# A change to a kernel

A Trainium2 kernel in raw Bass. Each change is traced through the code before it is run; then its result is given, and at the end why.

## The inputs

From the reference program:

~~~python
D_MODEL = 1024
BATCH = 1
SEQ = 256
DEPTH = 2
RNN_WIDTH = D_MODEL // 2
RNN_BLOCKS = 8
RNN_BLOCK = RNN_WIDTH // RNN_BLOCKS
CONV_WIDTH = 4
RGLRU_C = 8.0
ATTN_HEADS = 4
ATTN_HEAD_DIM = 64
ATTN_V_DIM = 2 * ATTN_HEAD_DIM
QK_WIDTH = ATTN_HEADS * 2 * ATTN_HEAD_DIM
ATTN_WIDTH = ATTN_HEADS * ATTN_V_DIM
ROPE_THETA = 10000.0
Q_BLOCK = 128
NEG_INF = -1e30
SSM_WIDTH = D_MODEL // 2
SSM_GROUP = 16
SSM_GROUPS = SSM_WIDTH // SSM_GROUP
SSM_STATE = 64
N_BRANCH = 3
IN_SPLITS = (RNN_WIDTH, 2 * RNN_WIDTH, 2 * RNN_WIDTH + QK_WIDTH, 2 * RNN_WIDTH + 2 * QK_WIDTH, 2 * RNN_WIDTH + 2 * QK_WIDTH + ATTN_WIDTH, 2 * RNN_WIDTH + 2 * QK_WIDTH + ATTN_WIDTH + SSM_WIDTH)
IN_COLS = IN_SPLITS[-1] + N_BRANCH * D_MODEL
N_GROUPS = 4
EXPERTS_PER_GROUP = 8
TOP_K_FINE = 2
EXPERT_FF = D_MODEL // 2
kernel_name = 'hybrid_rglru_diffattn_s5_hmoe'
~~~

The reference program's inputs, by name, type and shape:

~~~text
x: float32 [1, 256, 1024]
positions: int32 [1, 256]
mix_norm_g: float32 [2, 1024]
w_in: float32 [2, 1024, 6144]
conv_w: float32 [2, 4, 512]
conv_b: float32 [2, 512]
rg_wa: float32 [2, 8, 64, 64]
rg_ba: float32 [2, 512]
rg_wx: float32 [2, 8, 64, 64]
rg_bx: float32 [2, 512]
rg_lambda: float32 [2, 512]
lam_q1: float32 [2, 64]
lam_k1: float32 [2, 64]
lam_q2: float32 [2, 64]
lam_k2: float32 [2, 64]
subln_g: float32 [2, 128]
ssm_lambda_re: float32 [2, 32, 64]
ssm_lambda_im: float32 [2, 32, 64]
ssm_b_re: float32 [2, 32, 64, 16]
ssm_b_im: float32 [2, 32, 64, 16]
ssm_c_re: float32 [2, 32, 16, 64]
ssm_c_im: float32 [2, 32, 16, 64]
ssm_d: float32 [2, 32, 16]
ssm_log_dt: float32 [2, 32]
ssm_glu_w: float32 [2, 512, 512]
ssm_glu_b: float32 [2, 512]
proj_rnn: float32 [2, 512, 1024]
proj_attn: float32 [2, 512, 1024]
proj_ssm: float32 [2, 512, 1024]
w_out: float32 [2, 1024, 1024]
ffn_norm_g: float32 [2, 1024]
router_coarse_w: float32 [2, 1024, 4]
router_coarse_b: float32 [2, 4]
router_fine_w: float32 [2, 1024, 32]
router_fine_b: float32 [2, 32]
expert_w1: float32 [2, 4, 8, 1024, 512]
expert_w3: float32 [2, 4, 8, 1024, 512]
expert_w2: float32 [2, 4, 8, 512, 1024]
final_norm_g: float32 [1024]
~~~

## The kernel

This version passes the check below. Parts that the changes do not touch are left out, as marked.

~~~python
from contextlib import ExitStack
import concourse.bass as bass
from concourse import mybir
F32 = mybir.dt.float32
I32 = mybir.dt.int32
ALU = mybir.AluOpType
ACT = mybir.ActivationFunctionType
AX = mybir.AxisListType.X
ds = bass.ds
P = 128
DEPTH = 2
D = 1024
KD = D // P
SEQ = 256
TT = SEQ // P
W = 512
KW = W // P
GATE0 = 6 * W
HEADS = 4
HD = 64
HALF = HD // 2
JT = 16
NS = 64
GI = 16
NEXP = 32
PAIRS = NEXP // 2
SLOTS = 64
FF = 512
MAX_PASSES = SEQ // SLOTS
UNITS = 6
PAIR_UNITS = 12
UNIT = 2048
MIX_UNITS = 36
MIX_FILLS = MIX_UNITS // UNITS
C_ID, C_TRI, C_MASK, C_I64, C_I32, C_FREQ, C_LINIT, C_ONEM, C_I32M = 0, 128, 256, 384, 448, 480, 512, 514, 516
C_COLS = 548
R_DT, R_RE, R_IM, R_MIXG, R_FFNG, R_CW, R_CB, R_BA, R_BX, R_LAM, R_D, R_GLUB, R_SUB = (
    0, 16, 32, 48, 56, 64, 80, 84, 88, 92, 96, 100, 104)
R_ROWS = 105
LATE = 7
EARLY = 4 * (12 - LATE) - 15
PROJ_UNIT, GLU_UNIT, OUT_UNIT = (24, 28, 30), 26, 32
PARAM_ROWS = (
# ... lines 44 to 46 left out
N_ROWS = 1 + len(PARAM_ROWS)
N_PARAMS = 32
A_SMALL = 52, 136
BU_BANK = (4, 6, 4, 6, 4, 4, 4, 4)
MAGIC = 12582912.0
INV_2PI = 0.15915494309189535
PI = 3.141592502593994
PI_2A, PI_2B, PI_2C = 6.28125, 0.0019350051879882812, 3.0199159819567e-07
def mixer_units():
    units = []
    for c in (0, 5, 2, 3, 1, 4):
        units += [("in", c * W, kh) for kh in range(2)]
    for c in range(6):
        units += [("in", GATE0 + c * W, kh) for kh in range(2)]
    units += [("proj", 0, h) for h in range(2)]
    units += [("glu", 0, 0), ("glu", 1, 0)]
    units += [("proj", b, h) for b in (1, 2) for h in range(2)]
    units += [("out", h, kh) for h in range(2) for kh in range(2)]
    assert len(units) == MIX_UNITS
    return units
def hybrid_kernel(nc, a, consts, out):
    ctx = ExitStack()
    with ctx:
        def sb(name, shape, dt=F32):
            return ctx.enter_context(nc.sbuf_tensor(name, shape, dt))
        def sem(name):
            return ctx.enter_context(nc.semaphore(name))
        ring = sb("ring", [P, UNITS, UNIT])
        cst = sb("cst", [P, C_COLS])
# ... lines 76 to 103 left out
        wa = sb("wa", [P, KW, P])
        wx = sb("wx", [P, KW, P])
        bnat = sb("bnat", [P, 2, JT, 2 * GI])
        bmat = sb("bmat", [P, 2, KW, P])
        cdup = sb("cdup", [P, 2, KW, P])
# ... lines 109 to 112 left out
        rsn = sb("rsn", [P, TT, HALF])
        notreset = sb("notreset", [P, SEQ])
        small = sb("small", [P, 160])
# ... lines 116 to 119 left out
        passes = sb("passes", [P, 1], I32)
        passes_f = sb("passes_f", [P, 1])
        ones = sb("ones", [P, P])
        pos_i = sb("pos_i", [P, TT], I32)
        isreset = sb("isreset", [P, SEQ])
        ps = ctx.enter_context(nc.psum_tensor("ps", [P, 8, 512], F32))
# ... lines 126 to 128 left out
        rms_row = sb("rms_row", [P, SEQ])
        ident = cst[:, C_ID:C_ID + P]
        xe = work[:, 0, :].rearrange("p (k s) -> p k s", k=KD)
        ye = work[:, 1, :]
# ... lines 133 to 137 left out
        weighted = attn_o[:, :, P:2 * P]
        ring_ready = [sem(f"ring_ready{i}") for i in range(PAIR_UNITS)]
        unit_used = [sem(f"unit_used{i}") for i in range(PAIR_UNITS)]
        rows_ready, params_ready = sem("rows_ready"), sem("params_ready")
        arena_free = sem("arena_free")
        rotor_base, rotor_ready, rotor_used = sem("rotor_base"), sem("rotor_ready"), sem("rotor_used")
        pool_step = sem("pool_step")
        paced = sem("paced")
        start_ready = sem("start_ready")
        zeroed = sem("zeroed")
        out_ready = sem("out_ready")
        stored = sem("stored")
        layer_sems = []
        def lsem(name):
            s = sem(name)
            layer_sems.append(s)
            return s
        arrive = sem("arrive")
        release_pe, release_act = sem("release_pe"), sem("release_act")
        dve_step, act_step = lsem("dve_step"), lsem("act_step")
        dve_moe_step, act_moe_step = sem("dve_moe_step"), sem("act_moe_step")
        param_cols, col_copied = lsem("param_cols"), lsem("col_copied")
        raw_dt = lsem("raw_dt")
        b_turned, b_copied = lsem("b_turned"), lsem("b_copied")
        c_turned, c_copied = lsem("c_turned"), lsem("c_copied")
# ... lines 163 to 188 left out
        gather_done, xe_out, onehot_ready, weighted_ready = (
            sem("gather_done"), sem("xe_out"), sem("onehot_ready"), sem("weighted_ready"))
        ye_out = sem("ye_out")
        scat_done, scat_read = sem("scat_done"), sem("scat_read")
        rank_moved, layer_out, final_g_ready = sem("rank_moved"), sem("layer_out"), sem("final_g_ready")
        angle_ready, sine_ready = sem("angle_ready"), sem("sine_ready")
        final_in, final_out = sem("final_in"), sem("final_out")
        units = mixer_units()
        def unit(u):
            v = ring[:, u, :] if u < UNITS else arena[:, u - UNITS, :]
            return v.rearrange("p (k n) -> p k n", n=W)
        def mixer_fill(i, l, p0):
            return l * MIX_FILLS + p0 * PAIRS + i // UNITS
        def pair_fill(u, l, g):
            return (l + 1) * MIX_FILLS + g if u < UNITS else g
        def used_in_mixer(eng, i, l, p0):
            eng.wait_ge(unit_used[i % UNITS], mixer_fill(i, l, p0) + 2)
        def used_in_pair(eng, u, l, g):
            eng.wait_ge(unit_used[u], pair_fill(u, l, g) + 2)
        def doubling(eng, tc, tsn, n, power, t0, t1, j0, nj):
            er = pre[:, j0:j0 + nj, power, 0].unsqueeze(2).to_broadcast([P, nj, n])
            ei = pre[:, j0:j0 + nj, power, 1].unsqueeze(2).to_broadcast([P, nj, n])
            c, s = tc[:, :, 0:n], tsn[:, :, 0:n]
            yield eng.tensor_tensor(t0, c, er, ALU.mult)
            yield eng.tensor_tensor(t1, s, ei, ALU.mult)
            yield eng.tensor_tensor(tc[:, :, n:2 * n], t0, t1, ALU.subtract)
            yield eng.tensor_tensor(t0, c, ei, ALU.mult)
            yield eng.tensor_tensor(t1, s, er, ALU.mult)
            yield eng.tensor_tensor(tsn[:, :, n:2 * n], t0, t1, ALU.add)
        rotors = ((tcos[:, :, :], tsin[:, :, :]), tuple(stage[:, t, :].rearrange("p (j s) -> p j s", s=SEQ) for t in range(2)))
        block = ctx.enter_context(nc.Block())
        @block.gpsimd
        def _(pool):
            with pool.Fori(0, DEPTH) as l:
                steps = [0]
                def after(ins):
                    steps[0] += 1
                    ins.then_inc(pool_step, 1)
                    pool.wait_ge(pool_step, steps[0])
                pool.wait_ge(rotor_base, l + 1)
                for k in range(1, 4):
                    if k >= 2:
                        pool.wait_ge(rotor_used, l * 2 + k - 1)
                    pool.sem_inc(paced, 1)
                    tc, tsn = rotors[k % 2]
                    after(pool.tensor_copy(tc[:, :, 0:32], bcos[:, 4 * k:4 * k + 4, :]))
                    after(pool.tensor_copy(tsn[:, :, 0:32], bsin[:, 4 * k:4 * k + 4, :]))
                    for n in (5, 6, 7):
                        nj = min(4, SEQ >> n)
                        for j in range(0, 4, nj):
                            t0, t1 = (rotor_tmp[:, r, 0:nj << n].rearrange("p (j n) -> p j n", j=nj) for r in range(2))
                            for ins in doubling(pool, tc[:, j:j + nj], tsn[:, j:j + nj], 1 << n, n, t0, t1, 4 * k + j, nj):
                                after(ins)
                    pool.sem_inc(rotor_ready, 1)
                pool.sem_clear(pool_step)
        @block.sync
        def _(sp):
            w_in = a["w_in"].rearrange("l (kh k p) n -> l kh p k n", kh=2, p=P)
            w_out = a["w_out"].rearrange("l (kh k p) n -> l kh p k n", kh=2, p=P)
            proj = [a[n].rearrange("l (k p) n -> l p k n", p=P) for n in ("proj_rnn", "proj_attn", "proj_ssm")]
            glu = a["ssm_glu_w"].rearrange("l (h k p) n -> l h p k n", h=2, p=P)
            w1 = a["expert_w1"].rearrange("l g e (kh k p) f -> (l g e) kh p k f", kh=2, p=P)
            w3 = a["expert_w3"].rearrange("l g e (kh k p) f -> (l g e) kh p k f", kh=2, p=P)
            w2 = a["expert_w2"].rearrange("l g e (k p) n -> (l g e) p k n", p=P)
            def one(ap, l):
                v = ap[ds(l, 1)]
                names = " ".join("bcdef"[:len(v.shape) - 1])
                return v.rearrange(f"a {names} -> (a {names.split()[0]}) {' '.join(names.split()[1:])}")
            sp.dma_start(cst[:, :], consts).then_inc(start_ready, 16)
            sp.dma_start(x[:, :, :], a["x"].rearrange("b (t p) d -> (b p) t d", p=P)).then_inc(start_ready, 16)
            with nc.allow_non_contiguous_dma(reason="one position per partition"):
                sp.dma_start(pos_i[:, :], a["positions"].rearrange("b (t p) -> (b p) t", p=P)).then_inc(start_ready, 16)
            sp.dma_start(notreset[:, :].bitcast(I32), a["positions"].to_broadcast([P, SEQ])).then_inc(start_ready, 16)
            sp.wait_ge(zeroed, 1)
            with sp.Fori(0, DEPTH) as l:
                p0 = sp.value_load(passes[0:1, 0:1], min_val=0, max_val=MAX_PASSES * DEPTH)
                loads = [0]
                def load(dst, src):
                    loads[0] += 1
                    sp.dma_start(dst, src).then_inc(params_ready, 16)
                def rows(r, name, n):
                    v = a[name][ds(l, 1)]
                    names = "b c d"[:2 * len(v.shape) - 3]
                    sp.dma_start(raw[r:r + n, :], v.rearrange(f"a {names} -> (a {names})").rearrange("(n p) -> n p", p=P))\
                      .then_inc(rows_ready, 16)
                def fill(u, before, src, hold=False):
                    sp.wait_ge(unit_used[u], before + 1)
                    if hold:
                        sp.sem_inc(paced, 1)
                    src = src.rearrange("a p k n -> (a p) k n")
                    sp.dma_start(unit(u)[:, 0:src.shape[1], :], src).then_inc(ring_ready[u], 16)
                def mixer_units_from(first, end):
                    for i in range(first, end):
                        name, b, c = units[i]
                        if name == "in":
                            src = w_in[ds(l, 1), c, :, :, b:b + W]
                        elif name == "proj":
                            src = proj[b][ds(l, 1), :, :, c * W:(c + 1) * W]
                        elif name == "glu":
                            src = glu[ds(l, 1), b]
                        else:
                            src = w_out[ds(l, 1), c, :, :, b * W:(b + 1) * W]
                        fill(i % UNITS, mixer_fill(i, l, p0), src, hold=(i == 0))
                with nc.allow_non_contiguous_dma(reason="small parameters"):
                    sp.dma_start(ldt[:, :], a["ssm_log_dt"][ds(l, 1)].rearrange("a (j h) -> (a j) h", h=2)).then_inc(rows_ready, 16)
                    for row in PARAM_ROWS:
                        rows(*row)
                mixer_units_from(0, UNITS)
                with nc.allow_non_contiguous_dma(reason="small parameters"):
                    for n, name in enumerate(("ssm_b_re", "ssm_b_im")):
                        b = a[name][ds(l, 1)].rearrange("a (j h) n i -> (a h) n j i", h=2)
                        for h in range(2):
                            load(bnat[NS * h:NS * h + NS, n, :, GI * h:GI * h + GI], b[h])
                    for n, name in enumerate(("ssm_c_re", "ssm_c_im")):
                        c = a[name][ds(l, 1)].rearrange("a (k j h) i n -> (a j) h i k n", k=KW, h=2)
                        for j in range(4):
                            for h in range(2):
                                r = 32 * j + GI * h
                                load(cdup[r:r + GI, n, :, NS * h:NS * h + NS], c[j, h])
                    for t, name in ((wa, "rg_wa"), (wx, "rg_wx")):
                        g = a[name][ds(l, 1)].rearrange("a (k h) i j -> (a h) i k j", h=2)
                        for h in range(2):
                            load(t[64 * h:64 * h + 64, :, 64 * h:64 * h + 64], g[h])
                    for n, name in enumerate(("lam_q1", "lam_k1", "lam_q2", "lam_k2")):
                        load(lamv[:, n, :], a[name][ds(l, 1)].to_broadcast([P, HD]))
                    load(rbias[:, 0:4], a["router_coarse_b"][ds(l, 1)].to_broadcast([P, 4]))
                    load(rbias[:, 4:36], a["router_fine_b"][ds(l, 1)].to_broadcast([P, NEXP]))
                    load(rw[:, :, 0:4], a["router_coarse_w"][ds(l, 1)].rearrange("a (k p) n -> (a p) k n", p=P))
# ... lines 317 to 319 left out
                def fill_pair(p, i):
                    g = p * PAIRS + i
                    u = 0
                    for w in (w1, w3):
                        for kh in range(2):
                            for e in range(2):
                                if u == UNITS:
                                    sp.wait_ge(arena_free, l + 1)
                                    sp.sem_inc(paced, 1)
                                fill(u, pair_fill(u, l, g), w[ds(l * NEXP + i * 2 + e, 1), kh])
                                u += 1
                    for h in range(2):
                        for e in range(2):
                            fill(u, pair_fill(u, l, g), w2[ds(l * NEXP + i * 2 + e, 1), :, :, h * W:(h + 1) * W])
                            u += 1
                with sp.Fori(0, PAIRS) as i:
                    fill_pair(p0, i)
                sp.wait_ge(passes_sp, 1)
                sp.sem_clear(passes_sp)
                p1 = sp.value_load(passes[0:1, 0:1], min_val=0, max_val=MAX_PASSES * DEPTH)
                with sp.If(p0 + 1 < p1):
                    with sp.Fori(p0 + 1, p1) as p:
                        with sp.Fori(0, PAIRS) as i:
                            fill_pair(p, i)
            sp.wait_ge(layer_out, DEPTH)
            sp.dma_start(final_g, a["final_norm_g"].to_broadcast([P, D])).then_inc(final_g_ready, 16)
            sp.wait_ge(out_ready, 1)
            sp.dma_start(out.rearrange("b (t p) d -> (b p) t d", p=P), stage[:, :, :]).then_inc(stored, 16)
            sp.wait_ge(stored, 16)
        @block.tensor
        def _(pe):
            for u in range(PAIR_UNITS):
                pe.nop().then_inc(unit_used[u], 1)
            pe.wait_ge(start_ready, 64)
            pe.wait_ge(zeroed, 1)
            with pe.Fori(0, DEPTH) as l:
                p0 = pe.value_load(passes[0:1, 0:1], min_val=0, max_val=MAX_PASSES * DEPTH)
                pe.nop().then_inc(arrive, 1)
                pe.wait_ge(release_pe, 1)
                pe.sem_clear(release_pe)
                def turn_x(k0, k1):
                    for k in range(k0, k1):
                        for t in range(TT):
                            mm = pe.transpose(ps[:, k // 2, (k % 2) * SEQ + t * P:(k % 2) * SEQ + (t + 1) * P],
                                              x[:, t, k * P:(k + 1) * P], ident)
                    return mm
                def spread_rms(n):
                    pe.wait_ge(diag_ready, n)
                    pe.matmul(ps[:, 4, 0:SEQ], ones[:, :], attn_w[:, :], start=True, stop=True).then_inc(row_done, 1)
                turn_x(0, KD).then_inc(x_turned, 1)
                pe.wait_ge(raw_dt, 1)
                pe.transpose(ps[:, 6, 0:R_ROWS], raw[0:R_ROWS, :], ident[0:R_ROWS, 0:R_ROWS]).then_inc(param_cols, 1)
                spread_rms(1)
                def turn_bc():
                    pe.wait_ge(params_ready, (l + 1) * (16 * N_PARAMS))
                    for n in range(2):
                        for k in range(KW):
                            v = bnat[:, n, 4 * k:4 * k + 4, :].rearrange("p j c -> p (j c)")
                            mm = pe.transpose(ps[:, 4 + n, k * P:(k + 1) * P], v, ident)
                    mm.then_inc(b_turned, 1)
                    pe.wait_ge(col_copied, 1)
                    for n in range(2):
                        for k in range(KW):
                            mm = pe.transpose(ps[:, 6 + n, k * P:(k + 1) * P], cdup[:, n, k, :], ident)
                    mm.then_inc(c_turned, 1)
                def unit_ready(i):
                    pe.wait_ge(ring_ready[i % UNITS], (mixer_fill(i, l, p0) + 1) * 16)
                def in_part(c, kh, t):
                    i = 2 * c + kh
                    if t == 0:
                        if kh == 0 and c >= 2:
                            pe.wait_ge(chunk_out, c - 1)
                        unit_ready(i)
                    for k in range(4):
                        kk = 4 * kh + k
                        mm = pe.matmul(ps[:, 2 * (c % 2) + t, :], xT[:, kk, t * P:(t + 1) * P], unit(i % UNITS)[:, k, :],
                                       start=(kk == 0), stop=(kk == KD - 1))
                    if t == TT - 1:
                        mm.then_inc(unit_used[i % UNITS], 1)
                def in_half(c, kh):
                    for t in range(TT):
                        in_part(c, kh, t)
                def weights_first(bank, wt, m, k, yT, kk, last):
                    return pe.matmul(ps[:, bank + m // 2, (m % 2) * SEQ:(m % 2 + 1) * SEQ], wt[:, k, m * P:(m + 1) * P],
                                     yT[:, kk, :], start=(kk == 0), stop=(kk == last))
                def tile_T(c, m, bank):
                    for k in range(KD):
                        i = 2 * c + k // 4
                        mm = weights_first(bank, unit(i % UNITS), m, k % 4, xT, k, KD - 1)
                        if m == KW - 1 and k % 4 == 3:
                            mm.then_inc(unit_used[i % UNITS], 1)
                    return mm
                def in_half_T(c, h):
                    if h == 0:
                        if c >= 2:
                            pe.wait_ge(chunk_out, c - 1)
                        unit_ready(2 * c)
                        unit_ready(2 * c + 1)
                    for m in (2 * h, 2 * h + 1):
                        tile_T(c, m, 2 * (c % 2))
# ... lines 420 to 433 left out
                def turn_chunk(n):
                    if n == 0:
                        pe.wait_ge(rope_ready, 1)
                        pe.wait_ge(bu_read, 2)
                    else:
                        pe.wait_ge(turn_copied, n)
                    for k in range(KW):
                        for t in range(TT):
                            mm = pe.transpose(ps[:, 6 + k // 2, (k % 2) * SEQ + t * P:(k % 2) * SEQ + (t + 1) * P],
                                              qkv[:, t, n * W + k * P:n * W + (k + 1) * P], ident)
                    mm.then_inc(turned, 1)
                def rgate(n, wt):
                    if n == 0:
                        pe.wait_ge(conv_ready, 1)
                        pe.wait_ge(b_copied, 1)
                    else:
                        pe.wait_ge(c_copied, 1)
                    for k in range(KW):
                        mm = pe.matmul(ps[:, 4 + 2 * n + k // 2, (k % 2) * SEQ:(k % 2 + 1) * SEQ], wt[:, k, :],
                                       work[:, 0, k * SEQ:(k + 1) * SEQ], start=True, stop=True)
                    mm.then_inc(rgate_done, 1)
                def scores(n):
                    h, t = divmod(n, TT)
                    if n == 0:
                        pe.wait_ge(turn_copied, 2)
                        pe.wait_ge(bu_read, 4)
                    else:
                        pe.wait_ge(prob_in, n)
                    for c in range(2):
                        mm = pe.matmul(ps[:, 6 + c, 0:(t + 1) * P], qT[64 * c:64 * c + 64, h, t * P:(t + 1) * P],
                                       kT[64 * c:64 * c + 64, h, 0:(t + 1) * P], start=True, stop=True)
                    mm.then_inc(score_done, 1)
                def turn_w(n):
                    h, t = divmod(n, TT)
                    if n == 0:
                        pe.wait_ge(chunk_out, LATE)
                    pe.wait_ge(w_ready, n + 1)
                    for k in range(t + 1):
                        mm = pe.transpose(ps[:, 2, k * P:(k + 1) * P], attn_w[:, k * P:(k + 1) * P], ident)
                    mm.then_inc(wT_done, 1)
                def attend(n):
                    h, t = divmod(n, TT)
                    pe.wait_ge(wT_out, n + 1)
                    if n >= 1:
                        pe.wait_ge(o_out, n)
                    for k in range(t + 1):
                        mm = pe.matmul(ps[:, 3, 0:P], attn_wT[:, k, :], qkv[:, k, 2 * W + h * P:2 * W + (h + 1) * P],
                                       start=(k == 0), stop=(k == t))
                    mm.then_inc(o_done, 1)
# ... lines 483 to 500 left out
                def cy(k):
                    pe.wait_ge(s_ready, k + 1)
                    for q in range(4):
                        j = 4 * k + q
                        for n, (cm, w) in enumerate(((0, 0), (1, 1), (2, 2), (2, 3))):
                            mm = pe.matmul(ps[32 * q:32 * q + 32, 4, 0:SEQ], ccoef[:, cm, j, :],
                                           work[:, w, q * SEQ:(q + 1) * SEQ], start=(n == 0), stop=(n == 3))
                    mm.then_inc(y_done, 1)
# ... lines 509 to 590 left out
                def out_half(h, kh):
                    i = OUT_UNIT + 2 * h + kh
                    pe.wait_ge(proj_read, 5 + kh)
                    unit_ready(i)
                    wt = unit(i % UNITS)
                    for t in range(TT):
                        for k in range(4):
                            kk = 4 * kh + k
                            mm = pe.matmul(ps[:, 2 * h + t, :], xT[:, kk, t * P:(t + 1) * P], wt[:, k, :],
                                           start=(kk == 0), stop=(kk == KD - 1))
                    mm.then_inc(unit_used[i % UNITS], 1)
                def logits(h):
                    pe.wait_ge(xT_ready, 2 + h)
                    for t in range(TT):
                        for k in range(4 * h, 4 * h + 4):
                            mm = pe.matmul(ps[:, 6 + t, 0:36], xT[:, k, t * P:(t + 1) * P], rw[:, k, :],
                                           start=(k == 0), stop=(k == KD - 1))
                    return mm
# ... lines 609 to 624 left out
                pe.matmul(ps[:, 7, 64:96], ones[:, :], sel[:, 0, :], start=True, stop=False)
                pe.matmul(ps[:, 7, 64:96], ones[:, :], sel[:, 1, :], start=False, stop=True).then_inc(cum_done, 1)
                def gather(ready):
                    pe.wait_ge(onehot_ready, ready)
                    pe.wait_ge(xe_out, ready)
                    for k in range(KD):
                        for t in range(TT):
                            mm = pe.matmul(ps[:, 4 + k // 4, (k % 4) * P:(k % 4 + 1) * P], stage[:, t, k * P:(k + 1) * P],
                                           onehot[:, t, :], start=(t == 0), stop=(t == TT - 1))
                    mm.then_inc(gather_done, 1)
                def scatter(g):
                    for n in range(2 * TT):
                        h, t = divmod(n, TT)
                        pe.wait_ge(scat_read, g * (2 * TT) + n + 1)
                        pe.matmul(ps[:, 7 - n % 2, :], pgT[:, t * P:(t + 1) * P], ye[:, h * W:(h + 1) * W],
                                  start=True, stop=True).then_inc(scat_done, 1)
                pe.wait_ge(xn_ready, 1)
                gather((l + 1) + p0 * PAIRS)
                pe.wait_ge(blank_pair, 1)
                pe.wait_ge(passes_pe, 1)
                pe.sem_clear(passes_pe)
                p1 = pe.value_load(passes[0:1, 0:1], min_val=0, max_val=MAX_PASSES * DEPTH)
                with pe.Fori(p0, p1) as p:
                    with pe.Fori(0, PAIRS) as i:
                        g = p * PAIRS + i
                        pe.wait_ge(xe_out, g + (l + 2))
                        u = 0
                        for n in range(2):
# ... lines 653 to 678 left out
                        for h in range(2):
# ... lines 680 to 688 left out
                            u += 2
                pe.wait_ge(ye_out, p1 * PAIRS + 1)
                pe.wait_ge(pgT_out, p1 * PAIRS + 1)
                scatter(p1 * PAIRS + l)
        @block.scalar
        def _(act):
            act.wait_ge(start_ready, 64)
            act.wait_ge(zeroed, 1)
            act.nop().then_inc(xe_out, 1)
            act.nop().then_inc(ye_out, 1)
            act.nop().then_inc(pgT_out, 1)
            act.wait_ge(angle_ready, 1)
            act.activation(rsn[:, :, :], rsn[:, :, :], ACT.Sin).then_inc(sine_ready, 1)
            act.activation(rc[:, :, :], rc[:, :, :], ACT.Sin).then_inc(sine_ready, 1)
            with act.Fori(0, DEPTH) as l:
                p0 = act.value_load(passes[0:1, 0:1], min_val=0, max_val=MAX_PASSES * DEPTH)
                act.nop().then_inc(arrive, 1)
                act.wait_ge(release_act, 1)
                act.sem_clear(release_act)
                steps = [0]
                def after(ins):
                    steps[0] += 1
                    ins.then_inc(act_step, 1)
                    act.wait_ge(act_step, steps[0])
                def squares(c0, c1, s):
                    for t in range(TT):
                        after(act.activation(work[:, 3, c0:c1], x[:, t, c0:c1], ACT.Square, accum_out=small[:, s + t:s + t + 1]))
                def root(n, v, m):
                    act.wait_ge(var_ready, m)
                    act.activation(v, v, ACT.Sqrt).then_inc(root_ready, 1)
# ... lines 719 to 725 left out
                def serve(m, v, f):
                    act.wait_ge(fn_asked, m + 1)
                    act.activation(v, v, f).then_inc(fn_served, 1)
# ... lines 729 to 746 left out
                def turn_copy(n, dst):
                    act.wait_ge(turned, n + 1)
                    act.activation(dst, ps[:, 6:8, :].rearrange("p b (k s) -> p (b k) s", s=SEQ), ACT.Copy)\
                       .then_inc(turn_copied, 1)
# ... lines 751 to 782 left out
                def exponentials(n):
                    t = n % TT
                    act.wait_ge(prob_in, n + 1)
                    e, r = attn_e[:, n % 2], A_SMALL[n % 2]
                    for c in range(2):
                        ins = act.activation(e[:, c, 0:(t + 1) * P], e[:, c, 0:(t + 1) * P], ACT.Exp,
                                             bias=small[:, r + c:r + c + 1], scale=HD ** -0.5,
                                             accum_out=small[:, r + 2 + c:r + 3 + c])
                        after(ins)
                    act.nop().then_inc(prob_ready, 1)
                def late_chunk(j):
                    c, mh = LATE + j // 2, j % 2
                    if mh == 0:
                        act.wait_ge(late_done, j // 2 + 1)
                    else:
                        used_in_mixer(act, 2 * c + 1, l, p0)
                    k = (c - 6) * KW + 2 * mh
                    act.activation(gatesT[:, k:k + 2, :], ps[:, j % 2, :].rearrange("p (k s) -> p k s", s=SEQ),
                                   ACT.Sigmoid).then_inc(late_out, 1)
# ... lines 802 to 836 left out
                act.wait_ge(fn_asked, 5)
                act.activation(ro[:, 3, :, 8:12], ro[:, 3, :, 8:12], ACT.Exp).then_inc(fn_served, 1)
                act.wait_ge(fn_asked, 6)
                act.activation(small[:, 80:82], small[:, 80:82], ACT.Exp).then_inc(fn_served, 1)
                act.wait_ge(passes_act, 1)
                act.sem_clear(passes_act)
                p1 = act.value_load(passes[0:1, 0:1], min_val=0, max_val=MAX_PASSES * DEPTH)
                def gathered(n):
                    act.wait_ge(gather_done, n)
                    for k in range(KD):
                        ins = act.activation(xe[:, k, :], ps[:, 4 + k // 4, (k % 4) * P:(k % 4 + 1) * P], ACT.Copy,
                                             scale=col[:, R_FFNG + k:R_FFNG + k + 1])
                    ins.then_inc(xe_out, 1)
                gathered((l + 1) + p0 * PAIRS)
                with act.Fori(p0, p1) as p:
                    with act.Fori(0, PAIRS) as i:
                        g = p * PAIRS + i
                        used_in_pair(act, 3, l, g)
                        act.activation(sil, ps[:, 0, :], ACT.Silu).then_inc(silu_out, 1)
# ... lines 856 to 869 left out
        def _(dve):
            steps = [0]
            def after(ins):
                steps[0] += 1
                ins.then_inc(dve_step, 1)
                dve.wait_ge(dve_step, steps[0])
            def tt(o, i0, i1, op):
                after(dve.tensor_tensor(o, i0, i1, op))
            def tsc(o, i0, s1, s2, op0, op1=None):
                after(dve.tensor_scalar(o, i0, s1, s2, op0, op1) if op1 is not None
                      else dve.tensor_scalar(o, i0, s1, None, op0))
            def stt(o, i0, s, i1, op0, op1):
                after(dve.scalar_tensor_tensor(o, i0, s, i1, op0, op1))
            MUL, ADD, SUB, MAX, MIN, EQ = ALU.mult, ALU.add, ALU.subtract, ALU.max, ALU.min, ALU.is_equal
            def reduce_angle(th, kk, c):
                tsc(kk, th, INV_2PI, MAGIC, MUL, ADD)
                tsc(kk, kk, MAGIC, None, SUB)
                for part in (PI_2A, PI_2B, PI_2C):
                    stt(th, kk, -part, th, MUL, ADD)
                tsc(th, th, -PI, PI, MAX, MIN)
                stt(c, th, -1.0, th, MUL, MAX)
                tsc(c, c, -1.0, PI / 2, MUL, ADD)
            for v in (bnat, cdup, wa, wx):
                after(dve.memset(v[:], 0.0))
            after(dve.memset(xrT[:, :, 0:3], 0.0))
            after(dve.memset(ones[:, :], 1.0))
            after(dve.memset(passes_f[:, :], 0.0))
            after(dve.tensor_copy(passes[:, :], passes_f[:, :]))
            dve.nop().then_inc(zeroed, 1)
            dve.nop().then_inc(scat_read, 1)
            dve.nop().then_inc(scat_read, 1)
            dve.wait_ge(start_ready, 64)
            after(dve.tensor_copy(isreset[:, :], notreset[:, :].bitcast(I32)))
            tsc(isreset[:, :], isreset[:, :], 0.0, None, EQ)
            tsc(notreset[:, :], isreset[:, :], -1.0, None, ADD)
            after(dve.tensor_copy(small[:, 0:TT], pos_i[:, :]))
            for t in range(TT):
                tsc(rsn[:, t, :], cst[:, C_FREQ:C_FREQ + HALF], small[:, t:t + 1], None, MUL)
            kk = attn_w[:, 0:TT * HALF].rearrange("p (t e) -> p t e", t=TT)
            reduce_angle(rsn[:, :, :], kk, rc[:, :, :])
            dve.nop().then_inc(angle_ready, 1)
            dve.wait_ge(sine_ready, 2)
            with dve.Fori(0, DEPTH) as l:
                dve.wait_ge(arrive, 2)
                dve.sem_clear(arrive)
                for s in layer_sems:
                    dve.sem_clear(s)
                steps[0] = 0
                dve.nop().then_inc(release_pe, 1)
                dve.nop().then_inc(release_act, 1)
                p0 = dve.value_load(passes[0:1, 0:1], min_val=0, max_val=MAX_PASSES * DEPTH)
                dve.wait_ge(rows_ready, (l + 1) * (16 * N_ROWS))
                after(dve.tensor_copy(raw[0:16, :].rearrange("j (h n) -> j h n", h=2),
                                      ldt[:, :].unsqueeze(2).to_broadcast([16, 2, NS])))
                dve.nop().then_inc(raw_dt, 1)
                def normed(n, m, g0):
                    dve.wait_ge(ss_ready, n)
# ... lines 927 to 1032 left out
                def double(tc, tsn, n, power, t0, t1, j0, nj):
                    for ins in doubling(dve, tc, tsn, n, power, t0, t1, j0, nj):
                        after(ins)
# ... lines 1036 to 1041 left out
                def tables(k, tmp):
                    tc, tsn = rotors[k % 2]
                    after(dve.tensor_copy(tc[:, :, 0:32], bcos[:, 4 * k:4 * k + 4, :]))
                    after(dve.tensor_copy(tsn[:, :, 0:32], bsin[:, 4 * k:4 * k + 4, :]))
                    for n in (5, 6, 7):
                        t0, t1 = (tmp[:, r * 512:r * 512 + (4 << n)].rearrange("p (j n) -> p j n", j=4) for r in range(2))
                        double(tc, tsn, 1 << n, n, t0, t1, 4 * k, 4)
                def turn_in(m):
                    q = 2 * (m % 2)
                    dve.wait_ge(bu_done, m + 1)
                    bank = BU_BANK[m]
                    pr, pi = ps[:, bank:bank + 2, 0:SEQ], ps[:, bank:bank + 2, SEQ:2 * SEQ]
                    c, s = (v[:, q:q + 2, :] for v in rotors[m // 2 % 2])
                    w = [work[:, n, q * SEQ:(q + 2) * SEQ].rearrange("p (j s) -> p j s", j=2) for n in range(4)]
                    tt(w[0], pr, c, MUL)
                    tt(w[1], pi, s, MUL)
                    tt(w[2], pi, c, MUL)
                    tt(w[3], pr, s, MUL)
                    dve.nop().then_inc(bu_read, 1)
                def scans(k, n):
                    for q in range(4):
                        r = slice(q * SEQ, (q + 1) * SEQ)
                        m = MAG[:, 4 * k + q:4 * k + q + 1].to_broadcast([P, SEQ])
                        after(dve.tensor_tensor_scan(work[:, n + 1, r], m, work[:, n, r], 0.0, MUL, ADD))
                def recur_re(k):
                    tt(work[:, 0, :], work[:, 0, :], work[:, 1, :], ADD)
                    tt(work[:, 2, :], work[:, 2, :], work[:, 3, :], SUB)
                    scans(k, 0)
                def recur_im(k):
                    scans(k, 2)
                    c, s = (v.rearrange("p j s -> p (j s)") for v in rotors[k % 2])
                    tt(work[:, 0, :], work[:, 1, :], c, MUL)
                    tt(work[:, 2, :], work[:, 1, :], s, MUL)
                    tt(work[:, 1, :], work[:, 3, :], s, MUL)
                    tt(work[:, 3, :], work[:, 3, :], c, MUL)
                    dve.nop().then_inc(s_ready, 1)
                    if k < 2:
                        dve.nop().then_inc(rotor_used, 1)
                def y_out(k):
                    dve.wait_ge(y_done, k + 1)
                    stt(zT[:, k, :], uT[:, k, :], col[:, R_D + k:R_D + k + 1], ps[:, 4, 0:SEQ], MUL, ADD)
                    dve.nop().then_inc(y_read, 1)
# ... lines 1084 to 1087 left out
                def kws(v):
                    return v.rearrange("p (k s) -> p k s", k=KW)
# ... lines 1090 to 1104 left out
                def masked(n):
                    t = n % TT
                    dve.wait_ge(score_done, n + 1)
                    sc, e, r = ps[:, 6:8, 0:SEQ], attn_e[:, n % 2], A_SMALL[n % 2]
                    if t == 1:
                        after(dve.tensor_copy(e[:, :, 0:P], sc[:, :, 0:P]))
                    tt(e[:, :, t * P:(t + 1) * P], sc[:, :, t * P:(t + 1) * P],
                       mask.unsqueeze(1).to_broadcast([P, 2, P]), ADD)
                    after(dve.tensor_reduce(small[:, r:r + 2], e[:, :, 0:(t + 1) * P], AX, MAX))
                    tsc(small[:, r:r + 2], small[:, r:r + 2], -HD ** -0.5, None, MUL)
                    dve.nop().then_inc(prob_in, 1)
                def weights(n):
                    t = n % TT
                    e, r = attn_e[:, n % 2], A_SMALL[n % 2]
                    dve.wait_ge(prob_ready, n + 1)
                    after(dve.reciprocal(small[:, r + 4:r + 6], small[:, r + 2:r + 4]))
                    tt(small[:, r + 5:r + 6], small[:, r + 5:r + 6], small[:, 88:89], MUL)
                    if n >= 1:
                        dve.wait_ge(wT_done, n)
                    w = attn_w[:, 0:(t + 1) * P]
                    tsc(w, e[:, 0, 0:(t + 1) * P], small[:, r + 4:r + 5], None, MUL)
                    stt(w, e[:, 1, 0:(t + 1) * P], small[:, r + 5:r + 6], w, MUL, ADD)
                    dve.nop().then_inc(w_ready, 1)
                dve.wait_ge(chunk_out, 4)
                flat = work[:, 0, :], work[:, 1, :]
                for t in range(TT):
                    xx = qkv[:, t, 0:2 * W].rearrange("p (h c e) -> p h c e", c=2, e=HALF)
                    t0, t1 = (w.rearrange("p (h c e) -> p h c e", c=2, e=HALF) for w in flat)
                    cb, sbc = (v[:, t, :].unsqueeze(1).unsqueeze(1).to_broadcast([P, 4 * HEADS, 2, HALF]) for v in (rc, rsn))
                    tt(t0, xx, cb, MUL)
                    tt(t1, xx, sbc, MUL)
# ... lines 1136 to 1177 left out
                def gated(n):
                    b, h = divmod(n, 2)
                    used_in_mixer(dve, PROJ_UNIT[b] + h, l, p0)
                    bank = 2 * (n % 2)
                    gt = gatesT[:, b * KD + h * KW:b * KD + (h + 1) * KW, :]
                    mg = mT[:, h * KW:(h + 1) * KW, :]
                    prod = ps[:, bank:bank + 2, :].rearrange("p b (k s) -> p (b k) s", s=SEQ)
                    tt(mg if b == 0 else gt, prod, gt, MUL)
                    if b:
                        tt(mg if b == 1 else xT[:, h * KW:(h + 1) * KW, :], mg, gt, ADD)
                    dve.nop().then_inc(proj_read, 1)
# ... lines 1189 to 1215 left out
                def first_of_max(oh, v, n):
                    io, io_less = (cst[:, c:c + n].unsqueeze(1).to_broadcast([P, TT, n]) for c in (C_I32, C_I32M))
                    after(dve.tensor_reduce(m2, v, AX, MAX))
                    tt(oh, v, m2.unsqueeze(2).to_broadcast([P, TT, n]), EQ)
                    stt(oh, oh, -64.0, io, MUL, ADD)
                    after(dve.tensor_reduce(m3, oh, AX, MIN))
                    tt(oh, io_less, m3.unsqueeze(2).to_broadcast([P, TT, n]), EQ)
# ... lines 1223 to 1252 left out
                def one_hots(e0):
                    for e in range(2):
                        for t in range(TT):
                            ins = dve.tensor_scalar(onehot[:, t, e * SLOTS:(e + 1) * SLOTS], io64,
                                                    rank[:, t, ds(e0 + e, 1)], None, EQ)
                    return ins
                def weigh(e0):
                    for e in range(2):
                        for t in range(TT):
                            ins = dve.tensor_scalar(weighted[:, t, e * SLOTS:(e + 1) * SLOTS], io64,
                                                    rank[:, t, ds(e0 + e, 1)], gate[:, t, ds(e0 + e, 1)], EQ, MUL)
                    return ins
# ... lines 1265 to 1284 left out
                gt = gate[:, :, 0:NEXP]
                tt(gt, oh1, w1s.unsqueeze(2).to_broadcast([P, TT, NEXP]), MUL)
                tt(oh2, oh2, w2s.unsqueeze(2).to_broadcast([P, TT, NEXP]), MUL)
                tt(gt, gt, oh2, ADD)
                after(dve.tensor_copy(gate[:, :, NEXP:], gate[:, :, 0:2]))
                after(dve.memset(ye, 0.0))
                after(dve.memset(pgT, 0.0))
                dve.nop().then_inc(blank_pair, 1)
                weigh(0).then_inc(weighted_ready, 1)
                with dve.Fori(p0, p1) as p:
                    with dve.Fori(0, PAIRS) as i:
                        g = p * PAIRS + i
                        dve.wait_ge(gather_done, g + (l + 1))
                        one_hots(i * 2 + 2).then_inc(onehot_ready, 1)
                        dve.wait_ge(silu_out, g + 1)
# ... lines 1300 to 1313 left out
                for n in range(2 * TT):
                    h, t = divmod(n, TT)
                    dve.wait_ge(scat_done, (p1 * PAIRS + l) * (2 * TT) + n + 1)
                    xh = x[:, t, h * W:(h + 1) * W]
                    dve.tensor_tensor(xh, ps[:, 7 - n % 2, :], xh, ADD).then_inc(scat_read, 1)
                dve.wait_ge(scat_read, (p1 * PAIRS + l + 1) * (2 * TT) + 2)
                dve.nop().then_inc(layer_out, 1)
            done = steps[0]
            after(dve.tensor_copy(small[:, 90:91], ones[:, 0:1]))
            dve.nop().then_inc(final_in, 1)
            dve.wait_ge(final_out, 2)
            tsc(small[:, 2:4], small[:, 0:2], 1.0 / D, 1e-6, MUL, ADD)
            dve.nop().then_inc(final_in, 1)
            dve.wait_ge(final_out, 3)
            after(dve.reciprocal(small[:, 4:6], small[:, 2:4]))
# ... lines 1329 to 1349 left out
def kernel(**inputs):
# ... lines 1351 to 1356 left out
    for name, v in inputs.items():
# ... lines 1358 to 1361 left out
        aps[name] = nc.dram_tensor("in_" + name, v.shape, _mybir.dt.from_np(v.dtype), kind="ExternalInput").ap()
    arrays["consts"] = constants()
    consts = nc.dram_tensor("consts", (P, C_COLS), F32, kind="ExternalInput").ap()
    out = nc.dram_tensor("result", (1, SEQ, D), F32, kind="ExternalOutput").ap()
# ... lines 1366 to 1368 left out
~~~

## The check

Each version is built for the chip and then run in the instruction-level simulator with its race detector on. The run must end, and the outputs must be finite and agree with the reference within bounds. A version can fail by a data race, a semaphore race, a deadlock, NaN or inf, wrong values, a read of memory that it has not written, or a refusal by the build. The simulator fills memory that was never written with NaN and refuses most reads of bytes that still belong to an earlier tile.

## Change 1, to the kernel above

~~~diff
--- before.py
+++ after.py
@@ -143,7 +143,7 @@
         rotor_base, rotor_ready, rotor_used = sem("rotor_base"), sem("rotor_ready"), sem("rotor_used")
         pool_step = sem("pool_step")
         paced = sem("paced")
-        start_ready = sem("start_ready")
+        pos_ready = sem("pos_ready")
         zeroed = sem("zeroed")
         out_ready = sem("out_ready")
         stored = sem("stored")
@@ -152,8 +152,9 @@
             s = sem(name)
             layer_sems.append(s)
             return s
-        arrive = sem("arrive")
-        release_pe, release_act = sem("release_pe"), sem("release_act")
+        router_over, cleared = sem("router_over"), sem("cleared")
+        x_loaded = sem("x_loaded")
+        blocks_zeroed = sem("blocks_zeroed")
         dve_step, act_step = lsem("dve_step"), lsem("act_step")
         dve_moe_step, act_moe_step = sem("dve_moe_step"), sem("act_moe_step")
         param_cols, col_copied = lsem("param_cols"), lsem("col_copied")
@@ -219,6 +220,9 @@
         block = ctx.enter_context(nc.Block())
         @block.gpsimd
         def _(pool):
+            for v in (bnat, cdup, wa, wx):
+                ins = pool.memset(v[:], 0.0)
+            ins.then_inc(blocks_zeroed, 1)
             with pool.Fori(0, DEPTH) as l:
                 steps = [0]
                 def after(ins):
@@ -241,6 +245,11 @@
                                 after(ins)
                     pool.sem_inc(rotor_ready, 1)
                 pool.sem_clear(pool_step)
+                pool.wait_ge(router_over, 3)
+                pool.sem_clear(router_over)
+                for s in layer_sems:
+                    pool.sem_clear(s)
+                pool.sem_inc(cleared, 1)
         @block.sync
         def _(sp):
             w_in = a["w_in"].rearrange("l (kh k p) n -> l kh p k n", kh=2, p=P)
@@ -254,11 +263,11 @@
                 v = ap[ds(l, 1)]
                 names = " ".join("bcdef"[:len(v.shape) - 1])
                 return v.rearrange(f"a {names} -> (a {names.split()[0]}) {' '.join(names.split()[1:])}")
-            sp.dma_start(cst[:, :], consts).then_inc(start_ready, 16)
-            sp.dma_start(x[:, :, :], a["x"].rearrange("b (t p) d -> (b p) t d", p=P)).then_inc(start_ready, 16)
+            sp.dma_start(cst[:, :], consts).then_inc(x_loaded, 16)
+            sp.dma_start(x[:, :, :], a["x"].rearrange("b (t p) d -> (b p) t d", p=P)).then_inc(x_loaded, 16)
             with nc.allow_non_contiguous_dma(reason="one position per partition"):
-                sp.dma_start(pos_i[:, :], a["positions"].rearrange("b (t p) -> (b p) t", p=P)).then_inc(start_ready, 16)
-            sp.dma_start(notreset[:, :].bitcast(I32), a["positions"].to_broadcast([P, SEQ])).then_inc(start_ready, 16)
+                sp.dma_start(pos_i[:, :], a["positions"].rearrange("b (t p) -> (b p) t", p=P)).then_inc(pos_ready, 16)
+            sp.dma_start(notreset[:, :].bitcast(I32), a["positions"].to_broadcast([P, SEQ])).then_inc(pos_ready, 16)
             sp.wait_ge(zeroed, 1)
             with sp.Fori(0, DEPTH) as l:
                 p0 = sp.value_load(passes[0:1, 0:1], min_val=0, max_val=MAX_PASSES * DEPTH)
@@ -294,6 +303,7 @@
                     for row in PARAM_ROWS:
                         rows(*row)
                 mixer_units_from(0, UNITS)
+                sp.wait_ge(blocks_zeroed, 1)
                 with nc.allow_non_contiguous_dma(reason="small parameters"):
                     for n, name in enumerate(("ssm_b_re", "ssm_b_im")):
                         b = a[name][ds(l, 1)].rearrange("a (j h) n i -> (a h) n j i", h=2)
@@ -341,7 +351,7 @@
                     with sp.Fori(p0 + 1, p1) as p:
                         with sp.Fori(0, PAIRS) as i:
                             fill_pair(p, i)
-            sp.wait_ge(layer_out, DEPTH)
+            sp.wait_ge(layer_out, DEPTH + 1)
             sp.dma_start(final_g, a["final_norm_g"].to_broadcast([P, D])).then_inc(final_g_ready, 16)
             sp.wait_ge(out_ready, 1)
             sp.dma_start(out.rearrange("b (t p) d -> (b p) t d", p=P), stage[:, :, :]).then_inc(stored, 16)
@@ -350,13 +360,12 @@
         def _(pe):
             for u in range(PAIR_UNITS):
                 pe.nop().then_inc(unit_used[u], 1)
-            pe.wait_ge(start_ready, 64)
+            pe.wait_ge(x_loaded, 32)
             pe.wait_ge(zeroed, 1)
             with pe.Fori(0, DEPTH) as l:
                 p0 = pe.value_load(passes[0:1, 0:1], min_val=0, max_val=MAX_PASSES * DEPTH)
-                pe.nop().then_inc(arrive, 1)
-                pe.wait_ge(release_pe, 1)
-                pe.sem_clear(release_pe)
+                pe.wait_ge(cleared, l + 1)
+                pe.wait_ge(layer_out, l + 1)
                 def turn_x(k0, k1):
                     for k in range(k0, k1):
                         for t in range(TT):
@@ -365,6 +374,7 @@
                     return mm
                 def spread_rms(n):
                     pe.wait_ge(diag_ready, n)
+                    pe.wait_ge(xe_out, (l + 1) + p0 * PAIRS)
                     pe.matmul(ps[:, 4, 0:SEQ], ones[:, :], attn_w[:, :], start=True, stop=True).then_inc(row_done, 1)
                 turn_x(0, KD).then_inc(x_turned, 1)
                 pe.wait_ge(raw_dt, 1)
@@ -643,6 +653,7 @@
                 pe.wait_ge(blank_pair, 1)
                 pe.wait_ge(passes_pe, 1)
                 pe.sem_clear(passes_pe)
+                pe.nop().then_inc(router_over, 1)
                 p1 = pe.value_load(passes[0:1, 0:1], min_val=0, max_val=MAX_PASSES * DEPTH)
                 with pe.Fori(p0, p1) as p:
                     with pe.Fori(0, PAIRS) as i:
@@ -692,7 +703,7 @@
                 scatter(p1 * PAIRS + l)
         @block.scalar
         def _(act):
-            act.wait_ge(start_ready, 64)
+            act.wait_ge(x_loaded, 32)
             act.wait_ge(zeroed, 1)
             act.nop().then_inc(xe_out, 1)
             act.nop().then_inc(ye_out, 1)
@@ -702,9 +713,8 @@
             act.activation(rc[:, :, :], rc[:, :, :], ACT.Sin).then_inc(sine_ready, 1)
             with act.Fori(0, DEPTH) as l:
                 p0 = act.value_load(passes[0:1, 0:1], min_val=0, max_val=MAX_PASSES * DEPTH)
-                act.nop().then_inc(arrive, 1)
-                act.wait_ge(release_act, 1)
-                act.sem_clear(release_act)
+                act.wait_ge(cleared, l + 1)
+                act.wait_ge(layer_out, l + 1)
                 steps = [0]
                 def after(ins):
                     steps[0] += 1
@@ -840,6 +850,7 @@
                 act.activation(small[:, 80:82], small[:, 80:82], ACT.Exp).then_inc(fn_served, 1)
                 act.wait_ge(passes_act, 1)
                 act.sem_clear(passes_act)
+                act.nop().then_inc(router_over, 1)
                 p1 = act.value_load(passes[0:1, 0:1], min_val=0, max_val=MAX_PASSES * DEPTH)
                 def gathered(n):
                     act.wait_ge(gather_done, n)
@@ -889,8 +900,6 @@
                 tsc(th, th, -PI, PI, MAX, MIN)
                 stt(c, th, -1.0, th, MUL, MAX)
                 tsc(c, c, -1.0, PI / 2, MUL, ADD)
-            for v in (bnat, cdup, wa, wx):
-                after(dve.memset(v[:], 0.0))
             after(dve.memset(xrT[:, :, 0:3], 0.0))
             after(dve.memset(ones[:, :], 1.0))
             after(dve.memset(passes_f[:, :], 0.0))
@@ -898,7 +907,10 @@
             dve.nop().then_inc(zeroed, 1)
             dve.nop().then_inc(scat_read, 1)
             dve.nop().then_inc(scat_read, 1)
-            dve.wait_ge(start_ready, 64)
+            dve.nop().then_inc(cleared, 1)
+            dve.nop().then_inc(layer_out, 1)
+            dve.wait_ge(x_loaded, 32)
+            dve.wait_ge(pos_ready, 32)
             after(dve.tensor_copy(isreset[:, :], notreset[:, :].bitcast(I32)))
             tsc(isreset[:, :], isreset[:, :], 0.0, None, EQ)
             tsc(notreset[:, :], isreset[:, :], -1.0, None, ADD)
@@ -910,14 +922,9 @@
             dve.nop().then_inc(angle_ready, 1)
             dve.wait_ge(sine_ready, 2)
             with dve.Fori(0, DEPTH) as l:
-                dve.wait_ge(arrive, 2)
-                dve.sem_clear(arrive)
-                for s in layer_sems:
-                    dve.sem_clear(s)
+                p0 = dve.value_load(passes[0:1, 0:1], min_val=0, max_val=MAX_PASSES * DEPTH)
+                dve.wait_ge(cleared, l + 1)
                 steps[0] = 0
-                dve.nop().then_inc(release_pe, 1)
-                dve.nop().then_inc(release_act, 1)
-                p0 = dve.value_load(passes[0:1, 0:1], min_val=0, max_val=MAX_PASSES * DEPTH)
                 dve.wait_ge(rows_ready, (l + 1) * (16 * N_ROWS))
                 after(dve.tensor_copy(raw[0:16, :].rearrange("j (h n) -> j h n", h=2),
                                       ldt[:, :].unsqueeze(2).to_broadcast([16, 2, NS])))
@@ -1290,6 +1297,7 @@
                 after(dve.memset(ye, 0.0))
                 after(dve.memset(pgT, 0.0))
                 dve.nop().then_inc(blank_pair, 1)
+                dve.nop().then_inc(router_over, 1)
                 weigh(0).then_inc(weighted_ready, 1)
                 with dve.Fori(p0, p1) as p:
                     with dve.Fori(0, PAIRS) as i:
@@ -1318,8 +1326,8 @@
                     dve.tensor_tensor(xh, ps[:, 7 - n % 2, :], xh, ADD).then_inc(scat_read, 1)
                 dve.wait_ge(scat_read, (p1 * PAIRS + l + 1) * (2 * TT) + 2)
                 dve.nop().then_inc(layer_out, 1)
-            done = steps[0]
-            after(dve.tensor_copy(small[:, 90:91], ones[:, 0:1]))
+            dve.wait_ge(cleared, DEPTH + 1)
+            steps[0] = 0
             dve.nop().then_inc(final_in, 1)
             dve.wait_ge(final_out, 2)
             tsc(small[:, 2:4], small[:, 0:2], 1.0 / D, 1e-6, MUL, ADD)
~~~

### Trace

1. The hunks in order.
 - `start_ready` is replaced by `pos_ready`, with `x_loaded` added. `arrive`, `release_pe` and `release_act` go, and `router_over`, `cleared` and `blocks_zeroed` come.
 - Pool: memsets of `bnat`, `cdup`, `wa`, `wx`, then `blocks_zeroed`. At the layer end it waits `router_over` 3, clears it, clears every layer semaphore and increments `cleared`.
 - SP: `cst` and `x` count on `x_loaded`; the two position loads count on `pos_ready`. There is a wait on `blocks_zeroed` before the parameter loads, and `layer_out` is awaited at `DEPTH + 1`.
 - PE: `x_loaded` 32, `cleared` and `layer_out` at `l + 1`, an `xe_out` wait in `spread_rms`, and a `router_over` increment.
 - ACT: the same waits at entry, and a `router_over` increment.
 - DVE: the four memsets go. The prelude increments `cleared` and `layer_out`. Layer entry waits `cleared` instead of clearing the layer semaphores. There is a `router_over` increment after `blank_pair`, and the tail waits `cleared` 3 and sets `steps[0] = 0`.

2. Start loads. `x_loaded` gets 2 × 16 = 32 and `pos_ready` gets 2 × 16 = 32, and each wait asks for the full sum, so no partial count can pass. PE and ACT no longer wait for the positions. `pos_i` and `notreset` are read in the printed prelude by DVE only, after `dve.wait_ge(pos_ready, 32)`. ACT's sines wait on `angle_ready`. This closes.

3. Do the Pool memsets finish before the DMAs write the same tensors? Only the last memset increments. The Trainium skill's GPSIMD page says that each core starts instruction N+1 after its own share of N, and that completion needs all eight cores. The fourth memset's completion therefore implies the first three. `sp.wait_ge(blocks_zeroed, 1)` stands before the first `load(bnat...)`, and PE reads behind `params_ready`. A memset to SBUF is legal on Pool. This closes for the loads shown.

4. Counts of `cleared` and `layer_out`. The DVE prelude brings both to 1, so layer 0 passes at `l + 1 = 1`. Pool raises `cleared` to 2 at the end of layer 0's router, and DVE raises `layer_out` to 2 after the scatter. Layer 1 asks for 2 and 2. At the end both are 3: SP's `DEPTH + 1 = 3` and DVE's `cleared` 3 are met. No deadlock appears here.

5. `xe_out` in `spread_rms`. In layer 0 the value is 1 from ACT's nop, and the wait asks 1 + 0. During the layer it gains 1 for `gathered` plus 16 per pass, giving 2 + 16·p1. Layer 1 asks 2 + 16·p0, where its p0 is the earlier p1. It is reached.

6. `router_over`: three increments per layer, one each from PE, ACT and DVE. The next ones can only come after `cleared` rises, which follows Pool's clear in its own order. Each of the three stands after that engine's `passes_*` wait or the `blank_pair` nop. Whether any unprinted MoE line uses a layer semaphore cannot be seen.

7. The removed block at DVE layer entry carried `for s in layer_sems: dve.sem_clear(s)` before `steps[0] = 0`. Who now clears for layer 0? Pool's clear stands at the end of its Fori body, behind `pool.wait_ge(router_over, 3)`, so it first runs after layer 0's router. The value of 1 that opens layer 0 comes from DVE's own `dve.nop().then_inc(cleared, 1)`, with no clear behind it.

8. Is any layer semaphore nonzero by then? `dve_step` is `lsem("dve_step")`, and the DVE prelude's `after` increments it. Counting the new prelude:
 - memset `xrT`, memset `ones`, memset `passes_f`, copy to `passes`: 4.
 - copy `isreset`, two `tsc`, copy to `small`: 8.
 - two `tsc` on `rsn`: 10.
 - `reduce_angle`: 2 + 3 + 1 + 1 + 1 = 8, giving 18.

 So `dve_step` holds 18 on entering layer 0. ACT's prelude makes no `after` call, so `act_step` is 0 there and is sound.

9. Layer 0, first trip of DVE. `dve.wait_ge(cleared, 1)` passes. `steps[0] = 0` resets only the Python counter. Then `after(dve.tensor_copy(raw[0:16, :]...))` sets the count to 1, attaches an increment (18 to 19 on completion), and emits `dve.wait_ge(dve_step, 1)`. The semaphore already holds 18, so the wait passes while the copy is still in flight.

10. Does something else order the copy with its reader? The next line is `dve.nop().then_inc(raw_dt, 1)`. The Trainium skill's PSUM page says that a nop is a sequencer instruction, that it waits only for earlier instructions to be dispatched, and that its increment is no completion signal. PE has `pe.wait_ge(raw_dt, 1)` followed by `pe.transpose(ps[:, 6, 0:R_ROWS], raw[0:R_ROWS, :], ...)`, which reads rows 0 to 15. Nothing orders that read after the DVE write. Before the change, the clear made the wait for 1 real.

11. A middle trip: the n-th `after` waits for n, while the semaphore has 18 + completed. For n up to 18 every wait is void. For n = 40 the wait needs only 22 of this layer's increments, so up to 18 operations may be unfinished. Chains such as `turn_in` writing `work`, then a nop on `bu_read`, and `recur_im` then a nop on `s_ready`, all lose their completion guarantee. The skill's VectorE page also says that DVE's drain does not make a same-engine read-after-write safe.

12. End of layer 0: DVE's nop on `router_over` may precede its last `dve_step` increments, so Pool's clear is unordered with them. Values left behind would upset layer 1's count. This is a semaphore race, but far later than step 10. In layer 1 and in the tail, where `steps[0] = 0` follows `cleared` 3, the clear itself does exist.

13. Weighing. The stale 18 in `dve_step` holds on every schedule, from the first DVE instruction of layer 0. The unordered pair on `raw` between DVE and PE, with same-engine DVE pairs after it, is met first. The unordered clear comes later, and wrong values would be only a consequence. The forecast is a data race in layer 0.

Verdict before the run: it fails with a data race (chance of passing: 4 in 100).

### Result

The version read memory that it had not written, or went out of bounds.

~~~text
RuntimeError: Attempt to read data for sbuf tensor small (id: 41) accessed memory that's uninitialized
~~~

## Trying a fix

Steps 8, 9 and 11 found this: `dve_step` enters layer 0 at 18, so each DVE wait lags by up to 18 operations. The message names `small` but neither instruction nor columns; likely a read of a statistic whose writer is unfinished. The repair must empty `dve_step` between the prelude and layer 0.

~~~diff
--- before.py
+++ after.py
@@ -922,4 +922,5 @@
             dve.nop().then_inc(angle_ready, 1)
             dve.wait_ge(sine_ready, 2)
+            dve.sem_clear(dve_step)
             with dve.Fori(0, DEPTH) as l:
                 p0 = dve.value_load(passes[0:1, 0:1], min_val=0, max_val=MAX_PASSES * DEPTH)
~~~

All 18 prelude increments have been awaited before the clear, and the first layer increment follows it on the same engine, so layer 0 counts from zero. Layer 1 and the tail already follow the clear in Pool. With the waits real again, every `dve_step` increment before DVE's `router_over` nop has landed. The remaining risks are left-out lines: a layer semaphore used after `router_over`, an ACT tail that still counts on `act_step`, or a reader of the removed `small[:, 90:91]` copy. Chance of passing: 80 in 100.

The patched version passed the check.

The pass confirms that the stale `dve_step` was the fault; the run does not show which read of `small` failed, and the patched version was not run on a chip. The clear cures the fault and gives up no part of the change. "Each DVE wait lags" is too broad: the lag is only in waits on `dve_step`, those that `after` emits. The forecast's three remaining risks were guesses at left-out lines.

## Why change 1 failed

The rule comes from the code: `after` waits for `steps[0]`, so `dve_step` must be zero whenever `steps[0]` is set to zero. Before the change, DVE's own loop over `layer_sems` protected layer 0. A chip would be harmed too, by the stale same-engine reads that step 11 names.

The trace in hindsight. Steps 7 to 9 reached the cause, and the count of 18 in step 8 is right. Step 13 went wrong in ranking a data race first. It never asked whether the bytes read early had been written before. The check treats a read of unwritten memory as a failure of its own, so an early read of first-use bytes can stop the run in that way.

The printed code shows such bytes. DVE's printed prelude writes only `small[:, 0:TT]` of that tensor, while `masked` writes `small[:, r:r + 2]` with r = 52 or 136, then signals `prob_in` by a nop to ACT, which uses those columns as `bias`. Step 11 listed chains through `work` and none through `small`. Step 10's pair on `raw` is real but is not the one in the message.

Step 12's second fault, Pool's clear against late `dve_step` increments, depends on the same stale count. In the patched version each `after` waits for its full count before the `router_over` nop, so it is absent.

To carry over. When the clearing of a counting semaphore moves from a loop's start to its end, count what the prelude leaves in it before the first trip. If its waits become void or pass too early, check whether the bytes read early were ever written, since the check may report that instead of a race.
